# A change to a kernel

A Trainium2 kernel in raw Bass. Each change is traced through the code before it is run; then its result is given, and at the end why.

## The inputs

From the reference program:

~~~python
D_MODEL = 1024
BATCH = 1
SEQ = 256
DEPTH = 1
MEM_LEN = 256
DA_HEADS = 4
DA_HEAD_DIM = 64
DA_V_DIM = 2 * DA_HEAD_DIM
DA_QK_WIDTH = DA_HEADS * 2 * DA_HEAD_DIM
DA_WIDTH = DA_HEADS * DA_V_DIM
RW_HEADS = 4
RW_HEAD_DIM = 64
RW_WIDTH = RW_HEADS * RW_HEAD_DIM
RW_DECAY_LORA = 64
RW_AAA_LORA = 64
RW_GATE_LORA = 128
RW_COLS = 3 * RW_WIDTH + RW_DECAY_LORA + RW_AAA_LORA + RW_GATE_LORA
MEM_HEADS = 4
MEM_HEAD_DIM = 64
MEM_WIDTH = MEM_HEADS * MEM_HEAD_DIM
D_MIX = DA_WIDTH + RW_WIDTH + MEM_WIDTH
D_IN = 2 * DA_QK_WIDTH + DA_WIDTH + RW_COLS + MEM_WIDTH
Q_BLOCK = 128
N_GROUPS = 4
EXPERTS_PER_GROUP = 4
N_EXPERTS = N_GROUPS * EXPERTS_PER_GROUP
TOP_K_IN_GROUP = 2
D_EXPERT = 512
RMS_EPS = 1e-6
RW_GN_EPS = 64e-5
MASK_VALUE = -1e30
DEPTH_2 = 2
HEAD_DIM = 64
N_HEADS = D_MODEL // HEAD_DIM
A_HEADS = N_HEADS // 2
A_BRANCHES = ((128, 1), (512, 4), (2048, 16))
B_HEADS = N_HEADS - A_HEADS
B_Q_RANK = D_MODEL // 4
IDX_HEADS = 8
IDX_DIM = 32
TOPK_MAX = 256
def setup_inputs(seed=0):
    out = dict(first_inputs(seed))
    for name, value in second_inputs(seed + 1).items():
        if name != "x":
            out[name + "_2"] = value
    return out
def setup_inputs(seed=0):
    import zlib
    import numpy as np
    out = dict(_drawn_inputs(seed))
    spreads = {}
    factors = {'da_lambda_q2': 2.722,
     'da_lambda_k2': 22.514,
     'rw_w2': 22.561,
     'rw_k_k': 23.313,
     'rw_k_a': 3.92,
     'rw_gn_w': 18.435,
     'rw_gn_b': 29.231,
     'mem_norm': 7.357,
     'mem_q_norm': 7.652,
     'mem_k_norm': 8.0,
     'b_group_router': 15.965,
     'b_expert_router': 30.75,
     'final_g_2': 23.823,
     'hyb_cq_g_2': 49.007,
     'swa_sinks_2': 11.321,
     'da_q_norm': 8.0,
     'da_k_norm': 5.717,
     'da_lambda_q1': 46.376,
     'da_lambda_k1': 64.0,
     'da_subln': 6.274,
     'ffn_norm': 6.031,
     'norm_g_2': 2.695,
     'rel_bias_table_2': 3.867}
    for name, (base, spread) in spreads.items():
        noise = np.random.default_rng([zlib.crc32(name.encode()), seed]).standard_normal(out[name].shape)
        drawn = base * np.exp(spread * noise) if base else spread * noise
        out[name] = jnp.asarray(drawn.astype(out[name].dtype))
    for name, factor in factors.items():
        out[name] = (out[name] * factor).astype(out[name].dtype)
    return out
~~~

## The kernel

This version passes the check below. Parts that the changes do not touch are left out, as marked.

~~~python
from contextlib import ExitStack
import numpy as np
import concourse.bass as bass
from concourse import mybir
F32 = mybir.dt.float32
F32R = mybir.dt.float32r
I32 = mybir.dt.int32
ALU = mybir.AluOpType
ACT = mybir.ActivationFunctionType
AX = mybir.AxisListType
P = 128
S = 256
T = S // P
D = 1024
KD = D // P
HD = 64
SLOT_TILES = 3
SLOT = KD * SLOT_TILES * P
GU = 2 * KD * P
# ... lines 20 to 23 left out
D_FF, D_EXPERT, N_EXPERTS = 2816, 512, 16
FF_TILES = D_FF // P
EXPERT_TILES = D_EXPERT // P
MOE_TILES = N_EXPERTS * EXPERT_TILES
GROUPS = 4
GROUP_TILES = MOE_TILES // GROUPS
N_RW, N_QKV, N_MEM, N_OUT, N_HYB, N_SWA = 3, 5, 2, 3, 8, 4
RW_TILES = (6, 7, 2, 3, 0, 1, 4, 5)
RW0 = 0
QKV0 = RW0 + N_RW
MEM0 = QKV0 + N_QKV
OUT0 = MEM0 + N_MEM
MOE0 = OUT0 + N_OUT
FFA0 = MOE0 + MOE_TILES
# ... lines 38 to 44 left out
N_SLOTS = FFD0 + FF_TILES
# ... lines 46 to 74 left out
def block_program(nc, wstream, x_in, mem_in, pos_in, pos_cols_in, pcol_in, prow_in, smallw_in, const_in, table_in, bias_lookup_in,
                  bias_dram, out):
    ctx = ExitStack()
    with ctx:
        def sb(name, shape, dt=F32):
            return ctx.enter_context(nc.sbuf_tensor(name, shape, dt))
        sems = {}
        def S_(name):
            if name not in sems:
                sems[name] = ctx.enter_context(nc.semaphore(name))
            return sems[name]
# ... lines 86 to 93 stand in the diff
        pcol = sb("pcol", [P, PCOLS])
        prow = sb("prow", [P, PROWS])
        smallw = sb("smallw", [P, SMALLWS])
        const = sb("const", [P, CONSTW])
        posi = sb("posi", [P, S + T], I32)
        stat = sb("stat", [P, 256])
        crowd = sb("crowd", [P, 1], I32)
        arena_kb = 79
        arena = sb("arena", [P, arena_kb * 256])
        ps = ctx.enter_context(nc.psum_tensor("ps", [P, 8, 512], F32))
        def at(kb, *shape):
            n = int(np.prod(shape))
            o = int(kb * 256)
            assert o + n <= arena_kb * 256
            v = arena[:, o:o + n]
            names = "abcd"[:len(shape)]
            if len(shape) > 1:
                v = v.rearrange(f"p ({' '.join(names)}) -> p {' '.join(names)}", **dict(zip(names[1:], shape[1:])))
            return v
# ... lines 113 to 160 left out
        rw_x = at(24, KD, S)
# ... lines 162 to 184 left out
        mqT, mkT = at(42, 2, S), at(44, 2, S)
        sq_buf = at(60, T, 512)
        sq_mem = at(64, T, 256)
        dist = at(46, T, S)
        se = at(66, 4, 2, S)
# ... lines 190 to 195 stand in the diff
        sel_t = at(44, GROUPS, S)
        rt_taken = [0]
        def rts(*shape):
            n = int(np.prod(shape))
            o = rt_taken[0]
# ... lines 201 to 246 left out
            n_first = [j for j, it in enumerate(tiles) if it[0] != "T"]
# ... lines 248 to 262 left out
        side = {QKV0 + i: homes[3 * i:3 * i + 3] for i in range(N_QKV)}
        homes = [(mkv, 128 * j) for j in range(4)]
        side.update({MEM0 + i: homes[3 * i:3 * i + 3] for i in range(N_MEM)})
        def side_job(n, t):
            return T * (n - QKV0) + t
# ... lines 268 to 296 left out
        norms = [
# ... lines 298 to 301 left out
            dict(src=x_res, gain=g_of(3), norm=True), dict(src=x_res, gain=g_of(4), norm=True),
            dict(src=mixed, gain=onegain, norm=False), dict(src=x_res, gain=g_of(5), norm=True)]
        norms[0]["src"] = x_res
        mem_sb = at(44, T, D)
        mem_sq = (at(32, D), at(40, D))
# ... lines 307 to 313 stand in the diff
        def plus(value, i, per):
            return value if i is None else i * per + value
        def ff_loop(eng, tile, tiles, unroll=None):
            unroll = unroll or (EXPERT_TILES if tiles == MOE_TILES else 2)
            tile(0)
# ... lines 319 to 331 left out
        def _(sp):
            def load(part_, slot, n, i=None):
# ... lines 334 to 336 left out
                if n >= 2:
                    sp.wait_ge(S_(f"hi_{part_}"), plus(n - 1, i, 2))
                    sp.wait_ge(S_(f"lo_{part_}"), plus(n - 1, i, 2))
# ... lines 340 to 347 left out
            with sp.Fori(0, (N_SLOTS - 3) // 2) as i:
# ... lines 349 to 352 left out
            assert N_SLOTS % 2 == 1
            load("d", 0, N_SLOTS - 1)
# ... lines 355 to 359 left out
        def _(pool):
            def inverse_rms(i):
# ... lines 362 to 365 left out
                nc.gpsimd.tensor_scalar(meansq, ssq, RMS_EPS, None, ALU.add).then_inc(S_("meansq_ready"), 1)
# ... lines 367 to 413 left out
            for u in range(*ATT3):
# ... lines 415 to 418 left out
                nc.gpsimd.tensor_tensor(bz[:, u % 2, :, 0:w], un["z"],
                                        smask[:, un["t"], 0:w].unsqueeze(1).broadcast_to([P, 2, w]), ALU.add
# ... lines 421 to 424 left out
            for i in range(5, sum(n["norm"] for n in norms) + 1):
                inverse_rms(i)
        @block.scalar
        def _(act):
# ... lines 429 to 433 left out
            def split_hi(n, part_, i=None, per=0):
                slot = n % 2
                lo, hi = PIECES[part_]
                if n >= 2:
                    act.wait_ge(S_(f"{part_}_used"), plus(n - 1, i, per))
                act.wait_ge(S_(f"raw_{part_}{slot}"), plus(16 * (n // 2 + 1), i, 8 * per))
                nc.scalar.activation(w_hi[:, slot, lo:hi], raw[:, slot, lo:hi], ACT.Copy).then_inc(
                    S_(f"hi_{part_}"), 1)
            def proj(n, evacuate=True):
                if n + 1 < N_SLOTS and n >= OUT0:
# ... lines 444 to 449 left out
                last = None
# ... lines 451 to 458 left out
                for dst, src in groups:
                    last = nc.scalar.activation(dst, src, ACT.Copy)
                last.then_inc(S_("evacuated"), 1)
# ... lines 462 to 464 left out
            def side_out(n, t):
                act.wait_ge(*((S_("d_used"), n + 1) if t else (S_("side_psum"), n - QKV0 + 1)))
                tiles = side[n]
                for view in {id(v): v for v, _ in tiles}.values():
                    cols = [c for v, c in tiles if v is view]
                    j = [v is view for v, _ in tiles].index(True)
                    w = P * len(cols)
                    ins = nc.scalar.activation(view[:, t, cols[0]:cols[0] + w], ps[:, 6 + t, P * j:P * j + w], ACT.Copy)
                ins.then_inc(S_("side_out"), 1)
            def norm(c, wait=None):
                norm_squares(c, wait)
                norm_hi(c)
            def norm_squares(c, wait=None):
                n = norms[c]
                if n["norm"]:
                    if c:
                        act.wait_ge(S_("xs_ready"), normed[c])
                    for t in range(T):
                        if c:
                            act.wait_ge(S_(wait[0]), wait[1] + t if wait[0] == "y_added" else wait[1])
# ... lines 485 to 491 left out
            def norm_hi(c):
                n = norms[c]
                if n["norm"]:
                    act.wait_ge(S_("rstd_ready"), normed[c] + 1)
                    nc.scalar.activation((mem_sb if c == 1 else scaled)[:, 1, :], n["src"][:, 1, :], ACT.Copy,
                                         scale=rstd[:, 1:2]).then_inc(S_("xs1_ready"), 1)
                    if c == 0:
                        split_hi(0, "b")
                for q in range(4):
                    if c == 0 and q == 2:
                        split_hi(0, "d")
                    act.wait_ge(S_("tr_ready"), 4 * c + q + 1)
                    for k in (2 * q, 2 * q + 1):
                        ins = nc.scalar.activation(xT_hi[:, k, :], turned(c, k), ACT.Copy,
                                                   scale=n["gain"][:, k:k + 1])
# ... lines 507 to 531 left out
                    if i < u1:
                        exp_unit(i)
            def feed_forward(n0, tiles, f0):
                def tile(f, i=None, per=0):
                    n = n0 + f
# ... lines 537 to 546 stand in the diff
                ff_loop(act, tile, tiles)
            def gather(pair):
                for q in range(4):
                    act.wait_ge(S_("pick_psum"), 4 * pair + q + 1)
                    for k in (2 * q, 2 * q + 1):
                        ins = nc.scalar.activation(xT_hi[:, k, :], ps[:, 4 + q, S * (k % 2):S * (k % 2) + S],
                                                   ACT.Copy, scale=norms[3]["gain"][:, k:k + 1])
                    ins.then_inc(S_("pick_hi"), 1)
            def experts_by_group():
# ... lines 556 to 560 left out
                def h_hi_part(F, i=None, per=0):
                    b = F % 2
                    act.wait_ge(S_("ht_psum"), plus(F + 1, i, per))
                    if F >= 2:
                        act.wait_ge(S_("d_used"), plus(MOE0 + F - 1, i, per))
# ... lines 566 to 570 left out
                def tile(g, f, i, per):
# ... lines 572 to 578 left out
                    act.wait_ge(S_("b_used"), plus(n + 1, i, per))
                    if F >= 2:
                        act.wait_ge(S_("h_full"), plus(F - 1, i, per))
                    nc.scalar.activation(silu[:, b, 0:P], ps[:, 4 + b, 0:P], ACT.Silu).then_inc(S_("silu_ready"), 1)
# ... lines 583 to 591 left out
                split_hi(MOE0 + MOE_TILES, "d")
# ... lines 593 to 618 left out
            split_all(QKV0)
# ... lines 620 to 635 left out
            side_out(QKV0, 0)
            split_all(QKV0 + 1)
            side_out(QKV0, 1)
# ... lines 639 to 643 left out
            for c in range(T):
# ... lines 645 to 650 left out
                if c == 0:
                    split_all(QKV0 + 2)
                side_out(QKV0 + 1, c)
            side_out(QKV0 + 2, 0)
            for i in range(len(LEVELS) - 1):
# ... lines 656 to 661 left out
                if i < len(PIECES):
                    split_hi(QKV0 + 3, "abd"[i])
            side_out(QKV0 + 2, 1)
            split_all(QKV0 + 4)
            side_out(QKV0 + 3, 0)
            norm_squares(1, ("mem_loaded", 16))
            act.wait_ge(S_("rw_var"), 1)
            nc.scalar.activation(rw_st[:, 8:16], rw_st2[:, 0:8], ACT.Sqrt, bias=RW_GN_EPS, scale=1.0 / HD).then_inc(
                S_("rw_gnstd"), 1)
            side_out(QKV0 + 3, 1)
            split_all(MEM0)
            for t in range(T):
                side_out(QKV0 + 4, t)
            norm_hi(1)
            split_all(MEM0 + 1)
            for t in range(T):
                side_out(MEM0, t)
            split_all(OUT0)
            act.wait_ge(S_("qk_ss"), 1)
            nc.scalar.activation(hss[:, 0:32], hss[:, 0:32], ACT.Sqrt, bias=RMS_EPS, scale=1.0 / HD).then_inc(S_("qk_std"), 1)
            for t in range(T):
                side_out(MEM0 + 1, t)
# ... lines 684 to 756 left out
            act.wait_ge(S_("xs_ready"), sum(n["norm"] for n in norms))
# ... lines 758 to 763 left out
        def _(dve):
# ... lines 765 to 770 left out
            def split_lo(n, part_, i=None, per=0):
                slot = n % 2
                lo, hi = PIECES[part_]
                dve.wait_ge(S_(f"hi_{part_}"), plus(n + 1, i, per))
                tt(w_lo[:, slot, lo:hi], raw[:, slot, lo:hi], w_hi[:, slot, lo:hi].bitcast(F32), ALU.subtract
# ... lines 776 to 779 left out
            def proj(n, residual=False):
                if n + 1 < N_SLOTS:
                    split_all(n + 1)
                if residual:
# ... lines 784 to 787 left out
                    for t in range(T):
                        ins = tt(x_res[:, t, c:c + w], ps[:, pair + t, 0:w], x_res[:, t, c:c + w], ALU.add)
                    ins.then_inc(S_("evacuated"), 1)
            def norm(c):
                norm_scale(c)
                norm_lo(c)
            def norm_scale(c):
                n = norms[c]
# ... lines 796 to 799 left out
            def norm_lo(c):
                n = norms[c]
                if c == 0:
                    split_lo(0, "a")
                for q in range(4):
# ... lines 805 to 807 left out
                    for k in (2 * q, 2 * q + 1):
                        ins = stt(xT_lo[:, k, :], turned(c, k), n["gain"][:, k:k + 1], xT_hi[:, k, :].bitcast(F32),
                                  ALU.mult, ALU.subtract)
                    ins.then_inc(S_("xt_lo"), 1)
            def max_unit(u):
# ... lines 813 to 817 left out
                dst, src = se[:, r, :, 0:w], ps[:, 2 * (u % 2):2 * (u % 2) + 2, 0:w]
                if un["kind"] == "da":
                    ins = stt(dst, dist[:, un["t"], 0:w].unsqueeze(1).broadcast_to([P, 2, w]), DA_SLOPES[un["h"]], src,
                              ALU.mult, ALU.add)
                elif un["kind"] == "mem":
                    ins = nc.vector.tensor_copy(dst, src)
                else:
# ... lines 825 to 828 left out
                    ins = stt(dst, src, HD ** -0.5, z, ALU.mult, ALU.add)
                link(ins)
                nc.vector.tensor_reduce(nmax[:, r], dst, AX.X, ALU.max, negate=True).then_inc(S_("att_max"), 1)
                if un["kind"] == "c" and r == QUAD - 1:
# ... lines 833 to 836 left out
                    tt(nsink.rearrange("p (j t) m -> p j t m", t=T), nmax.rearrange("p (j t) m -> p j t m", t=T),
                       pr("sinks")[:, 2 * j:2 * j + 4].rearrange("p (j m) -> p j m", m=2).unsqueeze(2).broadcast_to(
                           [P, 2, T, 2]), ALU.add).then_inc(S_("sink_max"), 1)
            def combine_unit(u):
# ... lines 841 to 845 left out
                stt(se[:, r, 0, 0:w], se[:, r, 1, 0:w], nlam1, se[:, r, 0, 0:w], ALU.mult, ALU.add).then_inc(
                    S_("att_comb"), 1)
            def out_quad(u):
# ... lines 849 to 860 left out
                if un["kind"] == "c":
                    dve.wait_ge(S_("sink_exp"), (u - ATT4[0]) // QUAD + 1)
                    link(tt(d, d, esink[:, first % 8:first % 8 + QUAD], ALU.add))
# ... lines 864 to 888 left out
                link(nc.vector.match_replace(scw[:, 0:w], m8, src, GONE))
                if r == TOP_ROUNDS - 1:
                    link(tt(smask[:, t, 0:w], scw[:, 0:w], s_, ALU.is_equal))
                    ts(smask[:, t, 0:w], smask[:, t, 0:w], -BIG, None, ALU.mult).then_inc(S_("key_mask"), 1)
            def feed_forward(n0, tiles, f0, index):
# ... lines 894 to 902 stand in the diff
                    if gated:
                        e = f // EXPERT_TILES
                        g = gate_b[:, e, :] if i is None else gate_b[:, bass.ds(i + e, 1), :].rearrange(
# ... lines 906 to 912 stand in the diff
                    tt(h_lo[:, b, :], h32[:, b, :], h_hi[:, b, :].bitcast(F32), ALU.subtract).then_inc(S_("h_ready"), 1)
                    if n + 1 < N_SLOTS:
                        split_lo(n + 1, "d", i, per)
                ff_loop(dve, tile, tiles)
                for t in range(T):
                    dve.wait_ge(*((S_("d_used"), n0 + tiles) if t else (S_("y_tile"), index + 1)))
                    for half in range(2):
                        ins = stt(x_res[:, t, 512 * half:512 * half + 512], ps[:, 2 * t + half, :],
                                  1.0 if gated else 0.5, x_res[:, t, 512 * half:512 * half + 512], ALU.mult, ALU.add)
                    ins.then_inc(S_("y_added"), 1)
            def gather(pair):
                for q in range(4):
                    dve.wait_ge(S_("pick_hi"), 4 * pair + q + 1)
                    for k in (2 * q, 2 * q + 1):
                        ins = stt(xT_lo[:, k, :], ps[:, 4 + q, S * (k % 2):S * (k % 2) + S],
                                  norms[3]["gain"][:, k:k + 1], xT_hi[:, k, :].bitcast(F32), ALU.mult, ALU.subtract)
                    ins.then_inc(S_("pick_lo"), 1)
            def experts_by_group():
# ... lines 931 to 937 left out
                def h_lo_part(F, i=None, per=0):
                    b = F % 2
                    dve.wait_ge(S_("ht_hi"), plus(F + 1, i, per))
                    tt(h_lo[:, b, 0:P], ps[:, 6 + b, 0:P], h_hi[:, b, 0:P].bitcast(F32), ALU.subtract).then_inc(
                        S_("h_ready"), 1)
                def tile(g, f, i, per):
# ... lines 944 to 948 left out
                    if f % EXPERT_TILES == 0:
                        e = F // EXPERT_TILES
                        if F:
                            dve.wait_ge(S_("h_full"), plus(F, i, per))
                        nc.vector.tensor_copy(gate_cur, gate_pl[:, e:e + 1] if i is None else
                                              gate_pl[:, bass.ds(i + e, 1)]).then_inc(S_("gate_picked"), 1)
                        dve.wait_ge(S_("gate_picked"), plus(e + 1, i, 1))
                    dve.wait_ge(S_("silu_ready"), plus(F + 1, i, per))
                    stt(h32[:, b, 0:P], silu[:, b, 0:P], gate_cur, ps[:, 4 + b, P:2 * P], ALU.mult, ALU.mult).then_inc(
# ... lines 958 to 966 left out
                split_lo(MOE0 + MOE_TILES, "d")
                for t in range(T):
                    dve.wait_ge(S_("scattered" if t else "y_tile"), 1)
                    for half in range(2):
                        x = x_res[:, t, 512 * half:512 * half + 512]
                        ins = tt(x, ps[:, 2 * t + half, :], x, ALU.add)
# ... lines 973 to 983 left out
            def shift(*tiles):
# ... lines 985 to 988 left out
                for i, k in enumerate(tiles):
                    ins = stt(rw_x[:, k, :], rw_d[:, i, :], pc("mu")[:, k:k + 1], rw_x[:, k, :], ALU.mult, ALU.add)
# ... lines 991 to 1004 left out
            split_all(QKV0)
            dve.wait_ge(S_("lam_exp"), 1)
            link(tt(nlam, lame[:, 1:2], lame[:, 0:1], ALU.subtract))
            link(ts(nlam, nlam, -LAM_INIT, None, ALU.add))
            dve.wait_ge(S_("rw_sig"), 1)
            for j in range(2):
                for c in range(T):
                    w = slice(P * c, P * c + P)
                    ins = nc.vector.tensor_tensor_scan(two["cum"][:, j, w], cst("ones"), two["sig"][:, j, w], 0.0,
                                                       ALU.mult, ALU.add)
# ... lines 1015 to 1017 left out
            for j in range(2):
# ... lines 1019 to 1024 left out
                ins = tt(fac[:, j:j + 1], fac[:, j:j + 1], two["cum"][:, j, P + half:P + half + 1], ALU.add)
# ... lines 1026 to 1035 left out
            link(stt(two["kp"], two["kp"], 1.0, k_, ALU.add, ALU.mult))
# ... lines 1037 to 1046 left out
            split_all(QKV0 + 1)
            for c in range(T):
                if c:
                    split_all(QKV0 + 2)
                dve.wait_ge(S_("rw_gram"), c + 1)
                for a_bank, i in ((2, 0), (2, 1), (0, 0), (0, 1)):
# ... lines 1053 to 1055 left out
                    def masked(dst, bank, a, mask):
                        src = ps[:, bank, :].rearrange("p (j a t) -> p j a t", j=2, a=2)[:, :, a, :]
                        return tt(dst[:, u, :], src, cst(mask).unsqueeze(1).broadcast_to([P, 2, P]), ALU.mult)
# ... lines 1059 to 1074 left out
            for i in range(len(LEVELS) - 1):
                for g in range(T):
                    dve.wait_ge(S_("inv_mm"), 2 * i + g + 1)
                    for mat, bank in ((inv, 2), (invt, 4)):
                        if mat is invt or i < len(LEVELS) - 2:
                            v = mat[:, 4 * g:4 * g + 4].rearrange("p u t -> p (u t)")
                            ins = tt(v, v, ps[:, bank + g, :], ALU.subtract)
                    ins.then_inc(S_("inv_ready"), 1)
                if i < len(PIECES):
                    split_lo(QKV0 + 3, "abd"[i])
# ... lines 1085 to 1114 left out
            nc.vector.tensor_reduce(v2_, y2, AX.X, ALU.add).then_inc(S_("rw_var"), 1)
# ... lines 1116 to 1124 left out
            link(tt(yt, yt, pr("gn_b").unsqueeze(1).broadcast_to([P, T, S]), ALU.add))
            link(tt(ys, ys, y2, ALU.add))
# ... lines 1127 to 1130 left out
            dve.wait_ge(S_("side_out"), T * N_QKV)
            for a, v in enumerate((q_da, k_da)):
                link(tt(sq_buf, v, v, ALU.mult))
                ins = nc.vector.tensor_reduce(hss[:, 16 * a:16 * a + 16].rearrange("p (t g) -> p t g", t=T),
                                              sq_buf.rearrange("p t (g e) -> p t g e", e=HD), AX.X, ALU.add)
# ... lines 1136 to 1151 left out
            for t in range(T):
                stt(dist[:, t, :], dist[:, t, :], posc[:, t:t + 1], cst("causal")[:, S * t:S * t + S], ALU.subtract,
                    ALU.add)
            dve.wait_ge(S_("side_out"), T * (N_QKV + N_MEM))
            mk = mkv[:, :, 0:S]
            for a, v in enumerate((qm, mk)):
                link(tt(sq_mem, v, v, ALU.mult))
                ins = nc.vector.tensor_reduce(hss[:, 32 + 8 * a:40 + 8 * a].rearrange("p (t g) -> p t g", t=T),
                                              sq_mem.rearrange("p t (g e) -> p t g e", e=HD), AX.X, ALU.add)
# ... lines 1161 to 1174 left out
            nc.vector.tensor_reduce(hss[:, 0:8], sq_buf.rearrange("p t (g e) -> p (t g) e", e=P), AX.X, ALU.add
# ... lines 1176 to 1189 left out
            for t in range(T):
                ins = tt(rt_l[:, t, :], ps[:, t, 0:20], pr("b_router"), ALU.add)
# ... lines 1192 to 1196 left out
            link(nc.vector.tensor_reduce(rt_gm, grp, AX.X, ALU.max))
# ... lines 1198 to 1200 left out
            link(nc.vector.tensor_reduce(rt_rank, rt_one, AX.X, ALU.max))
            link(tt(rt_one, rt_one, wide(rt_rank, 4), ALU.is_equal))
            link(ts(rt_mask, rt_one, 1.0, BIG, ALU.subtract, ALU.mult))
            for t in range(T):
                ins = tt(rt_em[:, t, :].rearrange("p (g e) -> p g e", g=4), exps[:, t, :].rearrange("p (g e) -> p g e", g=4),
                         rt_mask[:, t, :].unsqueeze(2).broadcast_to([P, 4, 4]), ALU.add)
            link(ins)
            for m, hot in ((rt_m1, rt_h1), (rt_m2, rt_h2)):
                link(nc.vector.tensor_reduce(m, rt_em, AX.X, ALU.max))
                link(tt(hot, rt_em, wide(m, 16), ALU.is_equal))
                link(tt(hot, hot, desc16, ALU.mult))
                link(nc.vector.tensor_reduce(rt_rank, hot, AX.X, ALU.max))
                link(tt(hot, hot, wide(rt_rank, 16), ALU.is_equal))
                link(stt(rt_em, hot, -3 * BIG, rt_em, ALU.mult, ALU.add))
# ... lines 1215 to 1217 left out
            link(nc.vector.tensor_reduce(rt_crowd, rt_cum[:, 2, :], AX.X, ALU.max))
            nc.vector.tensor_copy(crowd[:, :], rt_crowd).then_inc(S_("crowd_ready"), 1)
            dve.wait_ge(S_("route_exp"), 1)
            link(nc.vector.tensor_reduce(rt_gs, rt_gx, AX.X, ALU.add))
            link(nc.vector.reciprocal(rt_ps, rt_gs))
            link(ts(rt_w1, rt_e21, 1.0, None, ALU.add))
# ... lines 1224 to 1228 left out
            tt(rt_gate, rt_h1, rt_h2, ALU.add).then_inc(S_("gates"), 1)
# ... lines 1230 to 1243 left out
            nc.vector.tensor_reduce(hss[:, 0:2], cqsq, AX.X, ALU.add).then_inc(S_("cq_ss"), 1)
# ... lines 1245 to 1250 left out
            for t in range(T):
# ... lines 1252 to 1255 left out
                for h in range(1, 8):
                    ins = stt(s_, relu[:, h % 4, h // 4, 0:w], widx[:, t, h:h + 1], s_, ALU.mult, ALU.add)
# ... lines 1258 to 1261 left out
                link(tt(s_, s_, cst("causal")[:, S * t:S * t + w], ALU.add))
# ... lines 1263 to 1283 left out
            dve.wait_ge(S_("rstd_ready"), sum(n["norm"] for n in norms) + 1)
# ... lines 1285 to 1288 left out
        def _(pe):
            mm = nc.tensor.matmul
            def mm3(out_, stat_, mov, start, stop):
                a = mm(out_, stat_[0], mov[0], start=start, stop=False)
                b = mm(out_, stat_[0], mov[1], start=False, stop=False)
                c = mm(out_, stat_[1], mov[0], start=False, stop=stop)
# ... lines 1295 to 1301 stand in the diff
            def norm(c, wait=None, added=None):
                n = norms[c]
                if added:
                    spare = ps[:, 0 if added[0] == "evacuated" else 4, :]
                    keep_busy(spare, 4)
                    pe.wait_ge(S_(added[0]), added[1])
                    keep_busy(spare, 4)
                    pe.wait_ge(S_("ssq_ready"), normed[c] + 1)
                    keep_busy(spare, 3)
                    pe.wait_ge(S_("rstd_ready"), normed[c] + 1)
                    keep_busy(spare, 3)
                if n["norm"]:
                    pe.wait_ge(S_("xs_ready"), normed[c] + 1)
                    pe.wait_ge(S_("xs1_ready"), normed[c] + 1)
                if wait:
# ... lines 1317 to 1324 stand in the diff
                    ins.then_inc(S_("tr_ready"), 1)
            def transposed(c, k):
                if c is not None and k % 2 == 0:
                    pe.wait_ge(S_("xt_lo"), 4 * c + k // 2 + 1)
            def proj(n, c=None):
# ... lines 1330 to 1334 left out
                wv = [w[:, s, :].rearrange("p (k c) -> p k c", k=KD) for w in (w_hi, w_lo)]
                jobs = []
                if n_first:
                    c0, w = n_first[0] * P, len(n_first) * P
                    for t in range(T):
                        jobs.append([(ps[:, pair + t, 0:w], [x[:, k, P * t:P * t + P] for x in (xT_hi, xT_lo)],
                                      [v[:, k, c0:c0 + w] for v in wv]) for k in range(KD)])
                for j, it, views in places:
                    if it[0] == "T":
                        jobs.append([(views[0], [v[:, k, P * j:P * j + P] for v in wv],
                                      [x[:, k, :] for x in (xT_hi, xT_lo)]) for k in range(KD)])
                for i, job in enumerate(jobs):
                    for k, (o, st, mv) in enumerate(job):
# ... lines 1348 to 1351 left out
                        last = mm3(o, st, mv, k == 0, k == KD - 1)
                last[0].then_inc(S_("a_used"), 1)
                last[1].then_inc(S_("b_used"), 1)
                last[2].then_inc(S_("d_used"), 1)
            def side_proj(n, t, c=None):
                job, s = side_job(n, t), n % 2
                if job >= T:
                    pe.wait_ge(S_("side_out"), job - 1)
                else:
                    pe.wait_ge(S_("evacuated"), evac_until(RW0 + 1))
                wv = [w[:, s, :].rearrange("p (k c) -> p k c", k=KD) for w in (w_hi, w_lo)]
                w = P * len(side[n])
                for k in range(KD):
                    if not t and k in PIECE_STEPS:
                        for half in ("hi", "lo"):
                            pe.wait_ge(S_(f"{half}_{PIECE_STEPS[k]}"), n + 1)
                    transposed(c, k)
                    last = mm3(ps[:, 6 + t, 0:w], [x[:, k, P * t:P * t + P] for x in (xT_hi, xT_lo)],
                               [v[:, k, 0:w] for v in wv], k == 0, k == KD - 1)
                    if t and k in (2, 5):
                        last[2].then_inc(S_("a_used" if k == 2 else "b_used"), 1)
                last[2].then_inc(S_("d_used" if t else "side_psum"), 1)
            def scores_unit(u):
# ... lines 1375 to 1378 left out
                for m in range(2):
                    o = slice(HD * m, HD * m + HD)
                    ins = mm(ps[:, 2 * (u % 2) + m, 0:w], un["q"][o, P * t:P * t + P], un["k"][o, 0:w], start=True,
# ... lines 1382 to 1394 left out
            def pv_unit(u):
# ... lines 1396 to 1400 left out
                for m in range(1 if da else 2):
                    for kb in range(nk):
# ... lines 1403 to 1406 left out
                        ins = mm(o, pt[:, u % 2, m * nk + kb, :], v, start=kb == 0, stop=kb == nk - 1)
# ... lines 1408 to 1416 left out
            def feed_forward(n0, tiles, f0, call):
                def down(f, i=None, per=0):
                    n, b = n0 + f, f % 2
                    s = n % 2
                    pe.wait_ge(S_("h_ready"), plus(f0 + f + 1, i, per))
                    pe.wait_ge(S_("hi_d"), plus(n + 1, i, per))
                    pe.wait_ge(S_("lo_d"), plus(n + 1, i, per))
                    for t in range(T):
                        for half in range(2):
                            c = GU + 512 * half
                            *_, last = mm3(ps[:, 2 * t + half, :], [h[:, b, P * t:P * t + P] for h in (h_hi, h_lo)],
                                          [w[:, s, c:c + 512] for w in (w_hi, w_lo)], f == 0, f == tiles - 1)
                        if f == tiles - 1 and t == 0:
                            last.then_inc(S_("y_tile"), 1)
                    last.then_inc(S_("d_used"), 1)
                def tile(f, i=None, per=0):
                    n, b = n0 + f, f % 2
                    s = n % 2
                    by_k = n0 == MOE0
                    if f >= 2:
                        pe.wait_ge(S_("h_ready"), plus(f0 + f - 1, i, per))
                    for g in range(2):
                        if not g or not by_k:
# ... lines 1440 to 1455 stand in the diff
                down(tiles - 1)
            def gather(pair):
                for q in range(4):
                    for k in (2 * q, 2 * q + 1):
                        for t in range(T):
                            ins = mm(ps[:, 4 + q, S * (k % 2):S * (k % 2) + S], scaled[:, t, P * k:P * k + P],
                                     sel[:, t, S * pair:S * pair + S], start=t == 0, stop=t == T - 1)
                    ins.then_inc(S_("pick_psum"), 1)
            def experts_by_group():
# ... lines 1465 to 1470 left out
                for g in range(GROUPS):
                    for t in range(T):
                        ins = mm(ps[:, 2, 4 * g:4 * g + 4], sel[:, t, P * g:P * g + P], rt_gate[:, t, 4 * g:4 * g + 4],
                                 start=t == 0, stop=t == T - 1)
                ins.then_inc(S_("sel_t_psum"), 1)
                def turn(F, i=None, per=0):
                    pe.wait_ge(S_("h_full"), plus(F + 1, i, per))
                    flip(ps[:, 6 + F % 2, 0:P], h32[:, F % 2, 0:P]).then_inc(S_("ht_psum"), 1)
                def down(F, first, last_, i=None, per=0):
                    n, b, g = MOE0 + F, F % 2, F // GROUP_TILES
                    pe.wait_ge(S_("h_ready"), plus(F + 1, i, per))
                    pe.wait_ge(S_("hi_d"), plus(n + 1, i, per))
                    pe.wait_ge(S_("lo_d"), plus(n + 1, i, per))
# ... lines 1484 to 1487 left out
                    for half in range(2):
                        c = GU + 512 * half
                        *_, ins = mm3(ps[:, 2 * (g % 2) + half, :], [h[:, b, 0:P] for h in (h_hi, h_lo)],
                                     [w[:, n % 2, c:c + 512] for w in (w_hi, w_lo)], first, last_)
                    ins.then_inc(S_("d_used"), 1)
                def tile(g, f, i, per):
# ... lines 1494 to 1496 left out
                    wv = [w[:, s, 0:GU].rearrange("p (k c) -> p k c", k=KD) for w in (w_hi, w_lo)]
                    if F >= 2:
                        pe.wait_ge(S_("h_full"), plus(F - 1, i, per))
                    for k in range(KD):
                        if f == 0 and g % 2 == 0 and k % 2 == 0:
                            pe.wait_ge(S_("pick_lo"), 4 * (g // 2) + k // 2 + 1)
                        if k % (KD // 2) == 0:
# ... lines 1504 to 1506 left out
                            pe.wait_ge(S_(f"hi_{part_}"), plus(n + 1, i, per))
                            pe.wait_ge(S_(f"lo_{part_}"), plus(n + 1, i, per))
                        *_, ins = mm3(ps[:, 4 + b, 0:2 * P],
                                      [x[:, k, P * (g % 2):P * (g % 2) + P] for x in (xT_hi, xT_lo)],
                                      [v[:, k] for v in wv], k == 0, k == KD - 1)
                        if k == KD // 2 - 1:
                            ins.then_inc(S_("a_used"), 1)
                    ins.then_inc(S_("b_used"), 1)
# ... lines 1515 to 1524 left out
                for t in range(T):
                    for half in range(2):
                        for g in range(GROUPS):
                            ins = mm(ps[:, 2 * t + half, :], sel_t[:, g, P * t:P * t + P],
# ... lines 1529 to 1535 left out
            mm(ps[:, 0, 0:2], cst("ones"), lamp, start=True, stop=True).then_inc(S_("lam_sum"), 1)
            pe.wait_ge(S_("tab_loaded"), 32)
            for v in range(2):
                ins = mm(ps[0:16, 1 + v, :], tab[0:34, :], oh[0:34, v, :], start=True, stop=True)
# ... lines 1540 to 1544 left out
            for j in range(2):
                mm(ps[:, 0, S * j:S * j + S], sw("w2a2")[0:64, P * j:P * j + P], rw_tanh[0:64, :], start=True, stop=True)
            for j in range(2):
                mm(ps[:, 1, S * j:S * j + S], sw("w2a2")[64:128, P * j:P * j + P], rw_x[64:128, 6, :], start=True, stop=True)
            for t in range(T):
                ins = mm(ps[:, 2, S * t:S * t + S], rw_sg[:, P * t:P * t + P], sw("g2"), start=True, stop=True)
# ... lines 1551 to 1553 left out
            for j in range(2):
                ins = mm(ps[:, 3, S * j:S * j + S], cst("blockones"), two["sq"][:, j, :], start=True, stop=True)
            ins.then_inc(S_("rw_kksum"), 1)
            side_proj(QKV0, 0)
            side_proj(QKV0, 1)
# ... lines 1559 to 1566 left out
            for t in range(T):
                for j in range(2):
                    ins = mm(ps[:, 3, 4 * t:4 * t + 4], rw_rk[:, j, P * t:P * t + P],
# ... lines 1570 to 1573 left out
            for c in range(T):
                if c:
                    side_proj(QKV0 + 1, 0)
# ... lines 1577 to 1579 left out
                for j in range(2):
                    for i in range(2):
                        o = slice(HD * i, HD * i + HD)
                        ar = rw_ar[o, j, c].rearrange("p a t -> p (a t)")
                        mm(ps[:, i, S * j:S * j + S], rw_b[o, j, w], ar, start=True, stop=True)
                        mm(ps[:, 2 + i, S * j:S * j + S], rw_k[o, j, w], ar, start=True, stop=True)
                        ins = mm(ps[:, 4 + i, P * j:P * j + P], rw_ar[o, j, c, 0, :], rw_b[o, j, w], start=True, stop=True)
                ins.then_inc(S_("rw_gram"), 1)
            side_proj(QKV0 + 1, 1)
            side_proj(QKV0 + 2, 0)
            pe.wait_ge(S_("gram_masked"), T)
            for i in range(len(LEVELS) - 1):
                pe.wait_ge(S_("lev_ready"), i + 1)
                for g in range(T):
                    pe.wait_ge(S_("inv_ready"), 2 * i + g + 1)
                    for u in range(4):
                        ins = mm(ps[:, g, P * u:P * u + P], levt[i % 2][:, 4 * g + u, :], inv[:, 4 * g + u, :],
                                 start=True, stop=True)
                    ins.then_inc(S_("inv_prod"), 1)
                for g in range(T):
                    pe.wait_ge(S_("prod_ready"), 2 * i + g + 1)
                    for u in range(4 * g, 4 * g + 4):
                        c = slice(P * (u % 4), P * (u % 4) + P)
                        if i < len(LEVELS) - 2:
                            mm(ps[:, 2 + g, c], invt[:, u, :], prod[:, u, :], start=True, stop=True)
                        ins = mm(ps[:, 4 + g, c], prod[:, u, :], invt[:, u, :], start=True, stop=True)
                    ins.then_inc(S_("inv_mm"), 1)
            pe.wait_ge(S_("inv_ready"), 2 * len(LEVELS))
            for c in range(T):
                if c:
                    pe.wait_ge(S_("s0_ready"), 1)
                for h in range(4):
# ... lines 1612 to 1614 left out
                    if c:
                        mm(r, rw_ar[o, j, c, 0, :], s0[o, j, :], start=True, stop=False)
                    ins = mm(r, l2t[:, 4 * c + h, :], v_tok[:, c, HD * h:HD * h + HD], start=c == 0, stop=True)
                ins.then_inc(S_("rw_rhs"), 1)
                if c == 0:
                    side_proj(QKV0 + 2, 1)
                pe.wait_ge(S_("rhs_ready"), c + 1)
                for h in range(4):
                    ins = mm(ps[:, 2, HD * h:HD * h + HD], invt[:, 4 * c + h, :], rhs_sb[:, h, :], start=True, stop=True)
                ins.then_inc(S_("rw_u"), 1)
                pe.wait_ge(S_("u_ready"), c + 1)
                if c == 0:
                    for h in range(4):
                        j = h // 2
                        o = ps[:, 3, HD * h:HD * h + HD]
                        mm(o, b_tok[:, P * j:P * j + P], u_sb[:, h, :], start=True, stop=False)
                        ins = mm(o, k_tok[:, P * j:P * j + P], v_tok[:, 0, HD * h:HD * h + HD], start=False, stop=True)
# ... lines 1632 to 1634 left out
                for h in range(4):
# ... lines 1636 to 1638 left out
                    if c:
                        mm(y, rw_ar[o, j, c, 1, :], s0[o, j, :], start=True, stop=False)
                    mm(y, m1t[:, 4 * c + h, :], u_sb[:, h, :], start=c == 0, stop=False)
                    ins = mm(y, m2t[:, 4 * c + h, :], v_tok[:, c, HD * h:HD * h + HD], start=False, stop=True)
                ins.then_inc(S_("rw_out"), 1)
# ... lines 1644 to 1653 stand in the diff
            pe.wait_ge(S_("rw_y_out"), T)
            pe.wait_ge(S_("qk_scaled"), 1)
            for a in range(2):
                for h in range(4):
                    for t in range(T):
# ... lines 1659 to 1674 left out
            pe.wait_ge(S_("xt_lo"), 4 * 3 + 4)
            rw = sw("router").rearrange("p (k c) -> p k c", k=KD)
            for k in range(KD):
                for x in (xT_hi, xT_lo):
                    ins = mm(ps[0:20, 3, 0:S], rw[:, k, :], x[:, k, :].bitcast(F32), start=k == 0 and x is xT_hi,
                             stop=k == KD - 1 and x is xT_lo)
# ... lines 1681 to 1686 left out
            for t, (a, b) in enumerate((("strict_t", None), ("strict_t", "ones"), ("ones", "ones"))):
                if b:
                    mm(ps[:, 2, 4 * t:4 * t + 4], cst(b), rt_one[:, 0, :], start=True, stop=False)
                ins = mm(ps[:, 2, 4 * t:4 * t + 4], cst(a), rt_one[:, min(t, 1), :], start=not b, stop=True)
# ... lines 1691 to 1695 left out
            with pe.Else():
                pe.wait_ge(S_("gates"), 1)
                for b in range(8):
                    if b >= 2:
                        pe.wait_ge(S_("gate_ready"), b - 1)
                    for e in (2 * b, 2 * b + 1):
                        for t in range(T):
                            o = S * (e % 2) + P * t
                            ins = mm(ps[:, b % 2, o:o + P], rt_gate[:, t, e:e + 1].broadcast_to([P, P]), ident,
# ... lines 1705 to 1722 left out
            for j in range(6):
                for k in range(2):
                    ins = mm(ps[:, 5 + j // 2, S * (j % 2):S * (j % 2) + S], wq[:, k, P * j:P * j + P], cqT[:, k, :],
# ... lines 1726 to 1728 left out
            for t in range(T):
                if t:
                    pe.wait_ge(S_("relu_ready"), t)
                for j in range(2):
                    for i in range(4):
                        o = slice(32 * i, 32 * i + 32)
                        ins = mm(ps[:, i, S * j:S * j + S], qiT[o, j, P * t:P * t + P], kiT[o, :], start=True, stop=True)
# ... lines 1736 to 1756 left out
def _tiles(w, n):
    return [w[:, P * j:P * j + P].reshape(KD, P, P).transpose(1, 0, 2) for j in range(n)]
def _projection_slots(out, at, tiles):
    for i, tile in enumerate(tiles):
        view = out[at + i // SLOT_TILES].reshape(P, KD, SLOT_TILES * P)
        view[:, :, P * (i % SLOT_TILES):P * (i % SLOT_TILES) + P] = tile
def _ff_slots(out, at, gate, up, down, by_k=False):
    n = gate.shape[1] // P
    v = out[at:at + n]
    for g, w in enumerate((gate, up)):
        pair = v[:, :, 0:GU].reshape(n, P, KD, 2, P)[:, :, :, g] if by_k else v[:, :, 0:GU].reshape(n, P, 2, KD, P)[:, :, g]
        pair[...] = w.reshape(KD, P, n, P).transpose(2, 1, 0, 3)
# ... lines 1769 to 1807 left out
def kernel(**inputs):
# ... lines 1809 to 1814 left out
    ws = _np.zeros((N_SLOTS, P, SLOT), f32)
# ... lines 1816 to 1818 left out
    _projection_slots(ws, QKV0, _tiles(_np.concatenate([w_in[:, 0:1536], w_in[:, 2560:2816]], 1), 14))
# ... lines 1820 to 1824 left out
    for at, layer, i in ((FFA0, 0, 0), (FFB0, 0, 1), (FFC0, 1, 0), (FFD0, 1, 1)):
# ... lines 1826 to 1838 left out
        at, n = PCOL[name]
# ... lines 1840 to 1875 left out
~~~

## The check

Each version is built for the chip and then run in the instruction-level simulator with its race detector on. The run must end, and the outputs must be finite and agree with the reference within bounds. A version can fail by a data race, a semaphore race, a deadlock, NaN or inf, wrong values, a read of memory that it has not written, or a refusal by the build. The simulator fills memory that was never written with NaN and refuses most reads of bytes that still belong to an earlier tile. The race detector takes semaphore waits and drains, with what follows from them, as order. Queue order serves between TensorE's matmuls and transposes, except in the row-tile case below; on another engine it does not order a compute instruction's write after an earlier compute instruction's read, whatever the distance. It also counts as data races, when nothing orders them, two engines on one PSUM bank and 32-partition quadrant, reads included; two matmuls from different row tiles of one tiling mode into one bank and quadrant; and two Pool instructions in which different Q7 cores both read or both write the same 16 partitions, the cores being counted from each operand's start partition. A wait on an engine's compute instruction covers its earlier compute instructions. Most reads of SBUF or PSUM bytes last written under another tensor's name are refused, padding included.

## Change 1, to the kernel above

~~~diff
--- before.py
+++ after.py
@@ -86,8 +86,8 @@
         raw = sb("raw", [P, 2, SLOT])
         w_hi = sb("w_hi", [P, 2, SLOT], F32R)
         w_lo = sb("w_lo", [P, 2, SLOT], F32R)
-        xT_hi = sb("xT_hi", [P, KD, S], F32R)
-        xT_lo = sb("xT_lo", [P, KD, S], F32R)
+        xT = sb("xT", [P, KD, 2, S], F32R)
+        xT_hi, xT_lo = xT[:, :, 0, :], xT[:, :, 1, :]
         h_hi = sb("h_hi", [P, 2, S], F32R)
         h_lo = sb("h_lo", [P, 2, S], F32R)
         x_res = sb("x_res", [P, T, D])
@@ -190,6 +190,7 @@
         pt = at(74, 2, 4, P)
         silu = at(0, 2, S)
         h32 = at(2, 2, S)
+        gate_sum, up_sum = at(4, 2, S), at(6, 2, S)
         gate_b = at(16, N_EXPERTS, S)
         y_grp = at(16, GROUPS, D)
         sel = at(40, T, GROUPS * P)
@@ -307,7 +308,7 @@
         norms[1]["src"] = mem_sb
         normed = [sum(n["norm"] for n in norms[:c]) for c in range(len(norms))]
         def turned(c, k):
-            bank = 6 + k // 2 % 2 if c == 1 else 4 + k // 2
+            bank = k // 2 if c == 1 else 4 + k // 2
             return ps[:, bank, S * (k % 2):S * (k % 2) + S]
         ffs = [(MOE0, MOE_TILES, 0), (FFA0, FF_TILES, MOE_TILES), (FFB0, FF_TILES, MOE_TILES + FF_TILES),
                (FFC0, FF_TILES, MOE_TILES + 2 * FF_TILES), (FFD0, FF_TILES, MOE_TILES + 3 * FF_TILES)]
@@ -537,10 +538,10 @@
                     if n + 1 < N_SLOTS:
                         split_hi(n + 1, "a", i, per)
                         split_hi(n + 1, "b", i, per)
-                    act.wait_ge(S_("b_used"), plus(n + 1, i, per))
+                    act.wait_ge(S_("gate_summed" if f0 else "moe_gate_summed"), plus(max(f0 - MOE_TILES, 0) + f + 1, i, per))
                     if f0 + f >= 2:
                         act.wait_ge(S_("h_ready"), plus(f0 + f - 1, i, per))
-                    nc.scalar.activation(silu[:, f % 2, :], ps[:, 4 + f % 2, 0:S], ACT.Silu).then_inc(
+                    nc.scalar.activation(silu[:, f % 2, :], gate_sum[:, f % 2, :], ACT.Silu).then_inc(
                         S_("silu_ready"), 1)
                     if n + 1 < N_SLOTS:
                         split_hi(n + 1, "d", i, per)
@@ -894,9 +895,20 @@
                 gated = index == 0
                 def tile(f, i=None, per=0):
                     n, b = n0 + f, f % 2
+                    def summed(dst, bank):
+                        return nc.vector.tensor_reduce(dst[:, b, :], ps[:, bank, :].rearrange("p (a s) -> p s a", a=2),
+                                                       AX.X, ALU.add)
                     if n + 1 < N_SLOTS:
                         split_lo(n + 1, "a", i, per)
+                    dve.wait_ge(S_("a_used"), plus(n + 1, i, per))
+                    if f >= 2:
+                        dve.wait_ge(S_("silu_ready"), plus(f0 + f - 1, i, per))
+                    summed(gate_sum, 4 + 2 * b).then_inc(S_("gate_summed" if f0 else "moe_gate_summed"), 1)
+                    if n + 1 < N_SLOTS:
                         split_lo(n + 1, "b", i, per)
+                    dve.wait_ge(S_("b_used"), plus(n + 1, i, per))
+                    summed(up_sum, 5 + 2 * b).then_inc(S_("up_summed" if f0 else "moe_up_summed"), 1)
+                    dve.wait_ge(S_("up_summed" if f0 else "moe_up_summed"), plus(max(f0 - MOE_TILES, 0) + f + 1, i, per))
                     dve.wait_ge(S_("silu_ready"), plus(f0 + f + 1, i, per))
                     if f >= 2:
                         dve.wait_ge(S_("d_used"), plus(n - 1, i, per))
@@ -906,7 +918,7 @@
                             "p o s -> p (o s)")
                         tt(silu[:, b, :], silu[:, b, :], g, ALU.mult).then_inc(S_("h_gated"), 1)
                         dve.wait_ge(S_("h_gated"), plus(f + 1, i, per))
-                    up = ps[:, 4 + b, S:2 * S]
+                    up = up_sum[:, b, :]
                     tt(h_hi[:, b, :], up, silu[:, b, :], ALU.mult)
                     tt(h32[:, b, :], up, silu[:, b, :], ALU.mult).then_inc(S_("h_full"), 1)
                     dve.wait_ge(S_("h_full"), plus(f0 + f + 1, i, per))
@@ -1295,7 +1307,7 @@
                 return a, b, c
             def flip(out_, in_):
                 return nc.tensor.transpose(out_, in_, ident)
-            steady = xT_hi.rearrange("p k s -> p (k s)")
+            steady = xT.rearrange("p k a s -> p (k a s)")
             def keep_busy(out_, n):
                 for _ in range(n):
                     mm(out_, xT_hi[:, 0, 0:P], steady[:, 0:out_.shape[1]], start=True, stop=True)
@@ -1317,8 +1329,6 @@
                     pe.wait_ge(S_(wait[0]), wait[1])
                 src = mem_sb if c == 1 else scaled if n["norm"] else n["src"]
                 for q in range(4):
-                    if c == 1 and q >= 2:
-                        pe.wait_ge(S_("xt_lo"), 4 * c + q - 1)
                     for k in (2 * q, 2 * q + 1):
                         for t in range(T):
                             ins = flip(turned(c, k)[:, P * t:P * t + P], src[:, t, P * k:P * k + P])
@@ -1440,16 +1450,21 @@
                             for part_ in "ab" if by_k else "ab"[g]:
                                 pe.wait_ge(S_(f"hi_{part_}"), plus(n + 1, i, per))
                                 pe.wait_ge(S_(f"lo_{part_}"), plus(n + 1, i, per))
+                        bank = ps[:, 4 + 2 * b + g, :]
                         for k in range(KD):
                             transposed(None if f or g else call, k)
                             c = (2 * k + g if by_k else g * KD + k) * P
-                            last = mm3(ps[:, 4 + b, S * g:S * g + S], [w[:, s, c:c + P] for w in (w_hi, w_lo)],
-                                       [x[:, k, :] for x in (xT_hi, xT_lo)], k == 0, k == KD - 1)
+                            both = xT[:, k].rearrange("p a s -> p (a s)")
+                            if not k:
+                                mm(bank, w_hi[:, s, c:c + P], both, start=True, stop=False)
+                            low = mm(bank[:, 0:S], w_lo[:, s, c:c + P], xT_hi[:, k, :], start=False, stop=False)
+                            if k:
+                                last = mm(bank, w_hi[:, s, c:c + P], both, start=False, stop=k == KD - 1)
                         if not by_k:
-                            last[2].then_inc(S_(("a_used", "b_used")[g]), 1)
+                            last.then_inc(S_(("a_used", "b_used")[g]), 1)
                     if by_k:
-                        last[1].then_inc(S_("a_used"), 1)
-                        last[2].then_inc(S_("b_used"), 1)
+                        low.then_inc(S_("a_used"), 1)
+                        last.then_inc(S_("b_used"), 1)
                     if f:
                         down(f - 1, i, per)
                 ff_loop(pe, tile, tiles)
@@ -1644,10 +1659,9 @@
                 if c == 0:
                     side_proj(QKV0 + 3, 0)
             side_proj(QKV0 + 3, 1)
-            for t in range(T):
-                side_proj(QKV0 + 4, t)
-            norm(1, ("side_out", T * N_QKV))
-            pe.wait_ge(S_("xt_lo"), 4 + 3)
+            side_proj(QKV0 + 4, 0)
+            norm(1)
+            side_proj(QKV0 + 4, 1)
             for n in range(MEM0, OUT0):
                 for t in range(T):
                     side_proj(n, t, 1 if n == MEM0 and not t else None)
~~~

### Trace

1. Hunks in order.
 - `xT` replaces `xT_hi` and `xT_lo`: one `[P, KD, 2, S]` F32R tensor with two strided views.
 - New arena views `gate_sum` (4 KiB offset) and `up_sum` (6 KiB offset).
 - `turned(1, k)` moves from banks 6 and 7 to banks 0 to 3.
 - ACT `feed_forward`: the Silu waits for `gate_summed` or `moe_gate_summed` and reads `gate_sum`.
 - DVE `feed_forward`: two `tensor_reduce` sums out of banks `4 + 2 * b` and `5 + 2 * b`, four semaphore names, and new waits on `a_used`, `b_used`, `silu_ready`.
 - DVE `up` becomes `up_sum[:, b, :]`.
 - `steady` is a view of all of `xT`.
 - PE `norm`: the `xt_lo` wait for `c == 1 and q >= 2` goes.
 - PE `feed_forward`: 512-wide matmuls into one bank per g, plus a 256-wide low matmul.
 - PE main: `side_proj(QKV0 + 4, 0)`, then `norm(1)` with no wait, then `side_proj(QKV0 + 4, 1)`. The waits on `side_out` 10 and `xt_lo` 7 go.

2. `xT` layout. The old pair took 2 × 8 × 256 × 4 = 16 KiB per partition, and the new tensor takes 8 × 2 × 256 × 4 = 16 KiB. `xT_hi[:, k, :]` is 256 contiguous elements at offset 512k, and `xT_lo[:, k, :]` is at 512k + 256. `xT[:, k].rearrange("p a s -> p (a s)")` is the contiguous 512, hi first. Every printed use but `steady` (step 7) indexes k first. Space and layout are unchanged in effect.

3. `gate_sum` and `up_sum`. Each is 2 × 256 × 4 = 2 KiB. `silu` holds 0 to 2 KiB, `h32` 2 to 4, `gate_sum` 4 to 6, `up_sum` 6 to 8, and `gate_b` starts at 16. These do not overlap one another. Other arena residents of 4 to 8 KiB are in lines left out.

4. Does the feed-forward arithmetic still form hi·hi + hi·lo + lo·hi? At k = 0, `mm(bank, w_hi, both, start=True)` covers all 512 columns, and `low` then adds w_lo·x_hi to columns 0:256. For k = 1..7 the low matmul precedes the wide one, and only k = 7 of the wide one has `stop`. The left half holds w_hi·x_hi + w_lo·x_hi and the right half w_hi·x_lo. `rearrange("p (a s) -> p s a", a=2)` reduced over X adds the halves. An output of 512 fp32 is exactly one 2 KiB bank, and the first matmul marks every column, so later ones accumulate, as the Trainium skill's PSUM page describes. The values agree.

5. Banks and counts there. b = 0 uses banks 4 and 5, b = 1 uses 6 and 7, and the down products use 0 to 3. Can tile f overwrite a bank that DVE still reads? At f = 2 PE waits for `h_ready` of f0 + 1, incremented by DVE after both sums of tile 0. That closes it.
 For the expert block, f0 = 0: `moe_gate_summed` reaches f + 1. For FFA0, f0 = 64: `gate_summed` needs max(0, 0) + f + 1. For FFB0, f0 = 86: 22 + f + 1, after 22 increments from FFA0. The counts fit.
 Reuse of `gate_sum[:, b]` at f waits for `silu_ready` f0 + f - 1, the Silu of f - 2. `up_sum` is read by DVE itself after a wait on its own semaphore. Its reuse at f follows the previous tile's wait on `h_full`, which covers the f - 2 multiplications.

6. Release order in `by_k`. `low.then_inc(a_used)` is on g = 1, k = 7. By then the gate group (g = 0) has ended, since matmuls complete in program order (the skill's TensorE page). The only later matmul reads w_hi at c = 15 × 128, in the upper half of the gate/up region. In the other blocks `a_used` is on the last gate matmul. DVE waits `a_used` before splitting "b" of n + 1, but PE needs only "b" of n for tile n, which was split one tile earlier. No cycle arises here.

7. `steady`. `steady[:, 0:512]` formerly spanned x_hi of k = 0 and 1, and now spans x_hi and x_lo of k = 0. `keep_busy` runs in `norm` only with `added`, and `norm(1)` passes none. Norm 0 fills both halves before later norms. Nothing unwritten is read by those calls.

8. The moved `norm(1)`. Could it destroy `xT` while `side_proj(QKV0 + 4, 1)` still has to read the old contents? PE writes only PSUM. `xT_hi` is rewritten by ACT in `norm_hi(1)`, which stands after:
 `for t in range(T): side_out(QKV0 + 4, t)`.
 With t = 1, `side_out` executes `act.wait_ge(S_("d_used"), n + 1)`. QKV0 = 3, so n = 7 and the wait is for `d_used` >= 8. The overwrite is ordered after the projection.

9. That same order raises the reverse question: what does PE need from ACT inside `norm(1)`? The unchanged head of PE `norm` has
 `pe.wait_ge(S_("xs_ready"), normed[c] + 1)` and `pe.wait_ge(S_("xs1_ready"), normed[c] + 1)` under `if n["norm"]`.
 The `norms[0]` and `norms[1]` entries are left out, but printed code fixes both flags. `split_hi(0, "b")` for c = 0 sits inside `if n["norm"]`, so norm 0 is normalised. `(mem_sb if c == 1 else scaled)` sits in the same block, and `norm_squares(1, ("mem_loaded", 16))` is called, so norm 1 is too. Hence `normed[1]` = 1, and PE waits for `xs1_ready` >= 2.

10. Who raises `xs1_ready` to 2? The printed increment is the activation in `norm_hi`, `.then_inc(S_("xs1_ready"), 1)`, once per norm. The second is `norm_hi(1)` on ACT. The ACT sequence is printed without a gap: `side_out(QKV0 + 3, 1)`, `split_all(MEM0)`, `side_out(QKV0 + 4, 0)`, `side_out(QKV0 + 4, 1)`, `norm_hi(1)`. No hunk alters it.

11. Who raises `d_used` to 8? `proj` gives one per slot, three for slots 0 to 2. `side_proj` gives one per slot at t = 1: slots 3, 4, 5, 6 bring it to 7. The eighth is the last matmul of `side_proj(QKV0 + 4, 1)`. Feed-forward increments come much later on PE.
 - PE: `side_proj(7, 0)` finishes and `side_psum` reaches 5; `norm(1)` waits for `xs1_ready` 2, which stands at 1.
 - ACT: `side_out(7, 0)` passes on `side_psum` 5; `side_out(7, 1)` waits for `d_used` 8, which stands at 7.
 Each wait is met only by an instruction behind the other. Before the change both halves of the projection preceded `norm(1)`, so `d_used` reached 8 first.

12. Could `split_all(MEM0)` block earlier? For n = 8 it needs the used counts at 7, given by slot 6, so ACT reaches `side_out` and sticks there.

13. Banks 0 to 3 for `turned(1, k)`. The rwkv output is evacuated under `rw_y_out`, whose full count `T` PE awaits only after `norm(1)`. The bank of `y` is in a left-out line, so whether the transposes could overwrite it is open. They are never issued anyway, because the wait of step 9 comes first. Removal of the `q >= 2` wait fits four distinct banks.

14. Weighing. The feed-forward rewrite holds in sums, banks and counts. The move of `norm(1)` ahead of `side_proj(QKV0 + 4, 1)` makes a PE–ACT cycle over `xs1_ready` and `d_used`, independent of timing. The possible conflict on banks 0 to 3 lies behind it. The forecast is a deadlock.

Verdict before the run: it deadlocks (chance of passing: 3 in 100).

### Result

The version deadlocked.

~~~text
DeadlockException: Deadlock detected!
simulate(): machine quiescent with 62 timeline(s) still parked — deadlock:
  core 0 I-175: parked on SemWait { wait: SyncWait { sync_type: semaphore, id: 135, ant_name: Some("att_out"), wait_mode: sem_ge_imm, wait_value: Some(3), wait_reg: None }, receive_overhead_ns: 8 }
  core 0 I-2734: parked on SemWait { wait: SyncWait { sync_type: semaphore, id: 145, ant_name: Some("xt_hi"), wait_mode: sem_ge_imm, wait_value: Some(5), wait_reg: None }, receive_overhead_ns: 7 }
  core 0 I-477: parked on SemWait { wait: SyncWait { sync_type: semaphore, id: 146, ant_name: Some("d_used"), wait_mode: sem_ge_imm, wait_value: Some(8), wait_reg: None }, receive_overhead_ns: 8 }
[cut]
~~~

## Trying a fix

Steps 9 to 11 found this: ACT's `d_used` 8 belongs to `side_out(QKV0 + 4, 1)`, and DVE's `xt_hi` 5 is `norm_lo(1)` starved by it. Raising `xs1_ready` before that `side_out` keeps the early transposes; `xT_hi` writes must stay behind it.

~~~diff
--- before.py
+++ after.py
@@ -491,10 +491,13 @@
                     if c == 0:
                         split_hi(0, "a")
+            def norm_rows(c):
+                act.wait_ge(S_("rstd_ready"), normed[c] + 1)
+                nc.scalar.activation((mem_sb if c == 1 else scaled)[:, 1, :], norms[c]["src"][:, 1, :], ACT.Copy,
+                                     scale=rstd[:, 1:2]).then_inc(S_("xs1_ready"), 1)
             def norm_hi(c):
                 n = norms[c]
                 if n["norm"]:
-                    act.wait_ge(S_("rstd_ready"), normed[c] + 1)
-                    nc.scalar.activation((mem_sb if c == 1 else scaled)[:, 1, :], n["src"][:, 1, :], ACT.Copy,
-                                         scale=rstd[:, 1:2]).then_inc(S_("xs1_ready"), 1)
+                    if c != 1:
+                        norm_rows(c)
                     if c == 0:
                         split_hi(0, "b")
@@ -672,6 +675,7 @@
             side_out(QKV0 + 3, 1)
             split_all(MEM0)
-            for t in range(T):
-                side_out(QKV0 + 4, t)
+            side_out(QKV0 + 4, 0)
+            norm_rows(1)
+            side_out(QKV0 + 4, 1)
             norm_hi(1)
             split_all(MEM0 + 1)
~~~

`xs1_ready` 2 now needs only `side_psum` 5 and `rstd_ready` 2, so PE can transpose, finish slot 7 and raise `d_used` to 8. The `xT` overwrite still follows that count. The early transposes into banks 0 to 3 are the risk: the `y` reads are likely ordered by ACT's earlier wait on `rw_var`. The arena at 4 to 8 KiB, with tenants in left-out lines, may hide another fault. Passing is likelier than not. Chance of passing: 77 in 100.

The patched version passed the check.

The patched version passed the simulator; it was not run on a chip. The run confirms that the cycle is gone and that the early transposes into banks 0 to 3 bring no fault there. The patch cures the fault: it adds no wait, and `norm(1)` stays ahead of `side_proj(QKV0 + 4, 1)`. ACT's `side_out(QKV0 + 4, 1)` now also stands behind the wait on `rstd_ready`. The forecast's ordering of the `y` reads by `rw_var` guessed at left-out lines.

## Why change 1 failed

The deciding rule is in the code: each queue's wait is met only by an instruction behind the other's wait. Before the change both halves of the projection stood ahead of `norm(1)` on PE, so the count that ACT awaits was reached before PE needed the scaled rows. A chip would be harmed too (not run): the Trainium skill's page on debugging hangs lists unsatisfiable semaphore waits as a cause.

The trace in hindsight. The forecast of a deadlock was right. Step 11 decided it, with steps 9 and 10. Step 8 also named the order that the repair had to keep. Step 3 left other residents of the 4 to 8 KiB range open, step 6 leaned on `PIECES`, whose definition is left out, and step 13 left open whether banks 0 to 3 still held the rwkv output. The patched version keeps those lines of the change and passes, which settles these doubts for the simulator only, and only for the paths that the run took.

To carry over. When work on one queue is moved ahead of other work, list what each wait in the moved block needs from other engines, and check that no queue on the way to that count first waits for the work now behind the block.
